# A change to a kernel

A Trainium2 kernel in raw Bass. Each change is traced through the code before it is run; then its result is given, and at the end why.

## The inputs

From the reference program:

~~~python
D_MODEL = 1024
BATCH = 1
SEQ = 1024
DEPTH = 1
DEC_BATCH = 8
DEC_SEQ = 1
PAST_LEN = 1024
PAGE_SIZE = 128
HEAD_DIM = 64
N_HEADS = 8
N_KV_HEADS = 2
GQA_GROUP = N_HEADS // N_KV_HEADS
WINDOW = 128
D_ATTN = N_HEADS * HEAD_DIM
D_KV = N_KV_HEADS * HEAD_DIM
D_LRU = 256
N_LRU_BLOCKS = 4
LRU_BLOCK = D_LRU // N_LRU_BLOCKS
LRU_CONV = 4
LRU_C = 8.0
D_SC = 256
SC_CONV = 3
D_MIX = D_ATTN + D_LRU + D_SC
D_IN = D_ATTN + 2 * D_KV + 2 * D_LRU + 3 * D_SC
D_FF = 2816
FFN_CONV = 3
EPS = 1e-6
kernel_name = "hymba_style_swa_rglru_shortconv_decoder_step"
_drawn_inputs = setup_inputs
def setup_inputs(seed: int = 0) -> dict:
    key = jax.random.key(seed)
    ks = jax.random.split(key, 32)
    nrm = jax.random.normal
    f32 = jnp.float32
    win = min(WINDOW, PAST_LEN)
    u = jax.random.uniform(ks[20], (DEPTH, D_LRU), f32, 0.9, 0.999)
    s = u ** (1.0 / LRU_C)
    lam = jnp.log(s) - jnp.log1p(-s)
    return {
        "x_prompt": nrm(ks[0], (BATCH, SEQ, D_MODEL), f32),
        "x_sample": nrm(ks[1], (DEC_BATCH, DEC_SEQ, D_MODEL), f32),
        "cache_k": nrm(ks[2], (DEPTH, DEC_BATCH, win, N_KV_HEADS, HEAD_DIM), f32),
        "cache_v": nrm(ks[3], (DEPTH, DEC_BATCH, win, N_KV_HEADS, HEAD_DIM), f32),
        "state_rglru": 0.5 * nrm(ks[4], (DEPTH, DEC_BATCH, D_LRU), f32),
        "state_lru_conv": 0.5 * nrm(ks[5], (DEPTH, DEC_BATCH, LRU_CONV - 1, D_LRU), f32),
        "state_sconv": 0.5 * nrm(ks[6], (DEPTH, DEC_BATCH, SC_CONV - 1, D_SC), f32),
        "state_ffn_conv": 0.5 * nrm(ks[7], (DEPTH, DEC_BATCH, FFN_CONV - 1, 2 * D_FF), f32),
        "g_mix": 1.0 + 0.02 * nrm(ks[8], (DEPTH, D_MODEL), f32),
        "w_in": nrm(ks[9], (DEPTH, D_MODEL, D_IN), f32) * D_MODEL ** -0.5,
        "sinks": 0.5 * nrm(ks[10], (DEPTH, N_HEADS), f32),
        "lru_conv_w": nrm(ks[11], (DEPTH, LRU_CONV, D_LRU), f32) * LRU_CONV ** -0.5,
        "lru_conv_b": 0.01 * nrm(ks[12], (DEPTH, D_LRU), f32),
        "lru_wa": nrm(ks[13], (DEPTH, N_LRU_BLOCKS, LRU_BLOCK, LRU_BLOCK), f32) * LRU_BLOCK ** -0.5,
        "lru_ba": 0.01 * nrm(ks[14], (DEPTH, D_LRU), f32),
        "lru_wi": nrm(ks[15], (DEPTH, N_LRU_BLOCKS, LRU_BLOCK, LRU_BLOCK), f32) * LRU_BLOCK ** -0.5,
        "lru_bi": 0.01 * nrm(ks[16], (DEPTH, D_LRU), f32),
        "lru_lambda": lam,
        "sc_conv_w": nrm(ks[17], (DEPTH, SC_CONV, D_SC), f32) * SC_CONV ** -0.5,
        "g_out": 1.0 + 0.02 * nrm(ks[18], (DEPTH, D_MIX), f32),
        "w_out": nrm(ks[19], (DEPTH, D_MIX, D_MODEL), f32) * D_MIX ** -0.5,
        "g_ffn": 1.0 + 0.02 * nrm(ks[21], (DEPTH, D_MODEL), f32),
        "w_up": nrm(ks[22], (DEPTH, D_MODEL, 2 * D_FF), f32) * D_MODEL ** -0.5,
        "ffn_conv_w": nrm(ks[23], (DEPTH, FFN_CONV, 2 * D_FF), f32) * FFN_CONV ** -0.5,
        "w_down": nrm(ks[24], (DEPTH, D_FF, D_MODEL), f32) * D_FF ** -0.5,
        "g_final": 1.0 + 0.02 * nrm(ks[25], (D_MODEL,), f32),
    }
def setup_inputs(seed=0):
    import zlib
    import numpy as np
    out = dict(_drawn_inputs(seed))
    spreads = {}
    factors = {'sinks': 8.0,
     'lru_ba': 8.0,
     'lru_bi': 8.0,
     'g_out': 29.919,
     'g_final': 21.907,
     'g_ffn': 7.19}
    for name, (base, spread) in spreads.items():
        noise = np.random.default_rng([zlib.crc32(name.encode()), seed]).standard_normal(out[name].shape)
        drawn = base * np.exp(spread * noise) if base else spread * noise
        out[name] = __import__('jax').numpy.asarray(drawn.astype(out[name].dtype))
    for name, factor in factors.items():
        out[name] = (out[name] * factor).astype(out[name].dtype)
    return out
~~~

## The kernel

This version passes the check below. Parts that the changes do not touch are left out, as marked.

~~~python
from contextlib import ExitStack
import numpy as np
import concourse.bass as bass
from concourse import mybir
F32 = mybir.dt.float32
F32R = mybir.dt.float32r
ALU = mybir.AluOpType
ACT = mybir.ActivationFunctionType
P = 128
D = 1024
KD = D // P
SEQ = 1024
NS = 8
T = SEQ + NS
NT = 3
TW = T // NT
LAST = TW - NS
HD = 64
G = 2
HG = 4
WIN = 128
NB = SEQ // WIN
FF = 2816
NF = FF // P
NG = NF // 2
EPS = 1e-6
SCALE = HD ** -0.5
MASKED = -1e30
C_LRU = 8.0
RAW, SPLIT = 3, 2
Z_SLOTS = 16
OUT_SLOT0 = Z_SLOTS
FFN_SLOT0 = OUT_SLOT0 + NT * KD
LOOP_SLOT0 = FFN_SLOT0 + 4
LOOPS = NG - 2
END_SLOT0 = LOOP_SLOT0 + 6 * LOOPS
LAST_SLOT0 = END_SLOT0 + 6
N_SLOTS = LAST_SLOT0 + 2
K_SLOT, LX_SLOTS, LG_SLOTS, V_SLOT, Q_SLOT0, SC_SLOTS, SU_SLOTS, SB_SLOT0 = 0, (1, 3), (2, 4), 5, 6, (10, 12), (11, 13), 14
Z_BLOCK = (0, 6, 7, 8, 9, 1, 2, 3, 4, 5, 10, 11, 13, 14, 12, 15)
FIRST_JOBS = tuple((s, t) for t in range(NT) for s in range(2))
FILL_JOB0 = NT * SC_SLOTS[0]
SB_JOB0 = NT * SB_SLOT0
X_SPLITS = NT * KD
OUT_JOB0 = NT * Z_SLOTS
FFN_JOB0 = OUT_JOB0 + NT * KD
LOOP_JOB0 = FFN_JOB0 + 12
END_JOB0 = LOOP_JOB0 + 12 * LOOPS
UNITS = NB * G
FILLS = NT * 6 * KD // UNITS
FIRST_FILLS = 4
SPLIT_AT = {0: 11, 2: 12, 5: 13, 8: 14, 9: 15, 12: OUT_SLOT0, 14: OUT_SLOT0 + 1}
X2_AT = {8: (0, 0, 1), 14: (0, 1, 3), 15: (0, 3, 5), 16: (0, 5, 7), 17: (0, 7, 8), 18: (1, 0, 2), 19: (1, 2, 4), 20: (1, 4, 6),
         21: (1, 6, 7), 22: (1, 7, 8)}
LO_AT = {9: 4, 12: 5, 15: 6, 18: 7, 21: 8, 24: 9, 27: 10}
PER_SLOT = 6
BLOCK_OF = (0, 2, 1, 3, 4, 5)
END_BLOCK_OF = (0, 1, 4, 5, 2, 3)
DOWN_SLOTS = (1, 3)
# ... lines 60 to 65 stand in the diff
    after, order = {}, []
    def put(place, name, reader):
        after.setdefault(place, []).append(name)
        order.append((name, reader))
    for t, j in enumerate((3, 5, 6)):
        put(j, ("norm", "x", t), "A")
    put(20, ("v", 0), "V")
    put(21, ("v", 1), "V")
    for t in range(NT):
        put(27 + t, ("norm", "B", t), "A")
    for i in range(UNITS):
        if i == 9:
            put(("early", i), ("norm", "A", 0), "A")
        if i >= 2:
            put(("step", i), ("pv", i - 2), "V")
        if i in (0, 2, 3):
            put(("step", i), ("sample", i), "V")
        if i == 13:
            put(("late", i), ("norm", "C", 0), "A")
    put(OUT_JOB0, ("pv", UNITS - 2), "V")
    put(OUT_JOB0, ("norm", "A", 1), "A")
    put(OUT_JOB0 + 1, ("pv", UNITS - 1), "V")
    for o, name in ((3, "C1"), (5, "A2"), (8, "C2"), (18, "X0")):
        put(OUT_JOB0 + o, ("norm", name[0], int(name[1])), "A")
    put(FFN_JOB0, ("norm", "X", 1), "A")
    put(FFN_JOB0 + 3, ("norm", "X", 2), "A")
    return after, order
AFTER, ORDER = pe_tasks()
TASK = {name: n for n, (name, _) in enumerate(ORDER)}
SIDE = [name for name, _ in ORDER if name[0] == "sample" or name in (("norm", "A", 0), ("norm", "C", 0), ("norm", "A", 1))]
MAIN = [name for name, _ in ORDER if name not in SIDE]
SQ_STEPS = (("x", 0), ("x", 1), ("x", 2), ("B", 0), ("A", 0), ("C", 0), ("A", 1), ("C", 1), ("A", 2), ("C", 2))
def last_job(s):
    if s < 2:
        return FIRST_JOBS.index((s, NT - 1))
    if s < SB_SLOT0:
        return NT * (s + 1) - 1
    if s < Z_SLOTS:
        return OUT_JOB0 - 2 + s - SB_SLOT0
    if s < FFN_SLOT0:
        return OUT_JOB0 + s - OUT_SLOT0
    if s < FFN_SLOT0 + 2:
        return FFN_JOB0 + 4 + s - FFN_SLOT0
    if s < LOOP_SLOT0:
        return FFN_JOB0 + NT * (s - FFN_SLOT0 + 1) - 1
    return LOOP_JOB0 + 12 * LOOPS - 1
# ... lines 112 to 138 left out
class Link:
    def __init__(self, eng, sem):
        self.eng, self.sem, self.n, self.i, self.per = eng, sem, 0, None, 0
    def __call__(self, ins):
        ins.then_inc(self.sem, 1)
        self.n += 1
        self.eng.wait_ge(self.sem, self.n if self.i is None else self.i * self.per + self.n)
# ... lines 146 to 150 left out
def build(nc, dram, outs):
    ctx = ExitStack()
    with ctx:
        def sb(name, shape, dt=F32):
            return ctx.enter_context(nc.sbuf_tensor(name, shape, dt))
        def sem(name):
            return ctx.enter_context(nc.semaphore(name))
# ... lines 158 to 173 left out
        rstd = zb[:, 10, :]
# ... lines 175 to 250 left out
        s_bc = xc[:, 488:520]
        s_q = xc[:, 520:520 + NS * 32].rearrange("p (b r) -> p b r", b=NS)
        s_q_own = xc[:, 520:520 + NS * 36].rearrange("p (b r) -> p b r", b=NS)[:, :, 0:HG]
        zflat = zb[:, 0:10, :].rearrange("p k t -> p (k t)")
        pad_g, pad_u = zflat[:, 0:PADC], zflat[:, PADC:2 * PADC]
        y_g, y_u = zflat[:, 2200:2200 + YC], zflat[:, 3300:3300 + YC]
        act_f = zflat[:, 4400:4400 + T]
        act_f2 = zflat[:, 6600:6600 + T]
        psum = ctx.enter_context(nc.psum_tensor("psum", [P, 8 * 512], F32))
        job_ps = [psum[:, 512 * b:512 * b + TW] for b in range(3)]
        down_ps = [psum[:, 512 * (3 + b):512 * (3 + b) + TW] for b in range(4)]
        first_ps = job_ps + down_ps[0:3]
        gate_ps = down_ps[0:3]
        score_ps = psum[:, 3 * 512:5 * 512].rearrange("p (c k) -> p c k", c=HG)
        trans_ps = psum[:, 5 * 512:7 * 512].rearrange("p (s q) -> p s q", s=2)
        task_ps = psum[:, 7 * 512:8 * 512]
        side_ps = psum[:, 2 * 512:3 * 512]
        raw_landed = [sem(f"raw_landed{r}") for r in range(RAW)]
        x_landed = [sem(f"x_landed{t}") for t in range(NT)]
        x0_landed = [sem(f"x0_landed{p}") for p in range(4)]
        x_back = [sem(f"x_back{m}") for m in range(KD)]
        const_landed = sem("const_landed")
        state_landed = sem("state_landed")
        gate_landed = sem("gate_landed")
        cache_landed = sem("cache_landed")
        gate_zeroed = sem("gate_zeroed")
        gates_done, gates_read = sem("gates_done"), sem("gates_read")
        a_scaled, b_scaled = sem("a_scaled"), sem("b_scaled")
        x2_hi_ready, x2_ready, x2_sq_ready, x2_added = sem("x2_hi_ready"), sem("x2_ready"), sem("x2_sq_ready"), sem("x2_added")
        w_hi_ready, w_lo_ready = sem("w_hi_ready"), sem("w_lo_ready")
        w0_hi_half, w0_lo_half = sem("w0_hi_half"), sem("w0_lo_half")
        h_hi_ready, h_ready = sem("h_hi_ready"), sem("h_ready")
        job_done, job_read = sem("job_done"), sem("job_read")
        task_done, read_a, read_v = sem("task_done"), sem("read_a"), sem("read_v")
        sq_ready, sq_sum_ready = sem("sq_ready"), sem("sq_sum_ready")
        consts_made = sem("consts_made")
        pe_link = sem("pe_link")
        v_link, a_link, p_link = sem("v_link"), sem("a_link"), sem("p_link")
        lam_ready, c8_ready = sem("lam_ready"), sem("c8_ready")
        scores_done, scores_read = sem("scores_done"), sem("scores_read")
        neg_max_ready, exp_done, probs_ready = sem("neg_max_ready"), sem("exp_done"), sem("probs_ready")
        trans_done, probs_t_ready = sem("trans_done"), sem("probs_t_ready")
        s_ready, s_neg_ready, s_exp_done = sem("s_ready"), sem("s_neg_ready"), sem("s_exp_done")
        xc_ready, decay_ready, bx_ready, root_done, gelu_done = sem("xc_ready"), sem("decay_ready"), sem("bx_ready"), sem("root_done"), sem("gelu_done")
        att_ready, b_ready, c_ready, ab_ready, cm_ready = sem("att_ready"), sem("b_ready"), sem("c_ready"), sem("ab_ready"), sem("cm_ready")
        scratch_free = sem("scratch_free")
# ... lines 297 to 306 stand in the diff
            return sq[:, g % 4, :]
        def f32(ap):
            return ap.bitcast(F32)
        block = ctx.enter_context(nc.Block())
        @block.sync
        def _(sp):
            w_dram = dram["w"]
            def load_slot(s, index, turn=None):
                if s >= RAW:
                    used = s - RAW + 1 if turn is None else turn * PER_SLOT + (s - RAW + 1)
                    sp.wait_ge(w_hi_ready, used)
                    sp.wait_ge(w_lo_ready, used)
                src = w_dram[index] if turn is None else w_dram[bass.ds(turn * PER_SLOT + index, 1)].rearrange("a p n -> (a p) n")
                sp.dma_start(raw[s % RAW][:, :], src).then_inc(raw_landed[s % RAW], 16)
            for p in range(4):
                k = slice(2 * p, 2 * p + 2)
                sp.dma_start(x_sb[:, k, tile(0)], dram["x"][:, k, tile(0)]).then_inc(x0_landed[p], 16)
                if p == 0:
                    load_slot(0, Z_BLOCK[0])
            load_slot(1, Z_BLOCK[1])
            for t in range(1, NT):
                sp.dma_start(x_sb[:, :, tile(t)], dram["x"][:, :, tile(t)]).then_inc(x_landed[t], 16)
            for s in range(2, Z_SLOTS):
                load_slot(s, Z_BLOCK[s])
                if s == 4:
                    sp.wait_ge(gate_zeroed, 1)
                    for b in range(4):
                        for w in range(2):
                            o = (b % 2) * HD
                            col = (w * 2 + b // 2) * P + o
                            sp.dma_start(gate_w[o:o + HD, col:col + HD], dram["gate_w"][w, b]).then_inc(gate_landed, 16)
                if s == 6:
                    sp.dma_start(ffn_st[:, :], dram["ffn_state"]).then_inc(state_landed, 16)
                    sp.dma_start(outs["k_old"], dram["k_keep"]).then_inc(stored, 16)
                    sp.dma_start(outs["v_old"], dram["v_keep"]).then_inc(stored, 16)
                if s == 9:
                    sp.wait_ge(job_read, NT * (V_SLOT + 1))
                    sp.dma_start(outs["k_new"], k_sb[:, SEQ - WIN:]).then_inc(kv_stored, 16)
                    sp.dma_start(outs["v_new"], vT[:, SEQ - WIN:]).then_inc(kv_stored, 16)
                if s == 10:
                    sp.wait_ge(b_ready, 2)
                    sp.dma_start(ck, dram["ck"]).then_inc(cache_landed, 16)
                    sp.dma_start(cv, dram["cv"]).then_inc(cache_landed, 16)
            for s in range(OUT_SLOT0, FFN_SLOT0 + RAW):
                load_slot(s, Z_SLOTS + (s - OUT_SLOT0) % KD if s < FFN_SLOT0 else s - OUT_SLOT0)
                if s == OUT_SLOT0 + 2:
                    sp.wait_ge(scratch_free, 1)
                    for m in range(FREE_EARLY[0]):
                        sp.dma_start(x_sb[:, m, :], dram["x"][:, m, :]).then_inc(x_back[m], 16)
                if s == OUT_SLOT0 + 3:
                    sp.wait_ge(task_done, done_at(("norm", "A", 1)))
                    for m in range(*FREE_EARLY):
                        sp.dma_start(x_sb[:, m, :], dram["x"][:, m, :]).then_inc(x_back[m], 16)
                    sp.wait_ge(job_read, OUT_JOB0)
                if OUT_SLOT0 + 4 <= s < OUT_SLOT0 + 4 + KD - FREE_EARLY[1]:
                    m = FREE_EARLY[1] + s - OUT_SLOT0 - 4
                    sp.dma_start(x_sb[:, m, :], dram["x"][:, m, :]).then_inc(x_back[m], 16)
                if s == OUT_SLOT0 + 8:
                    sp.wait_ge(stage_ready, 1)
                    for nm, src in (("h_last", h_stage), ("lru_state", lru_stage), ("sc_state", sc_stage)):
                        sp.dma_start(outs[nm], src[:, :, :]).then_inc(stored, 16)
            for s in range(FFN_SLOT0 + RAW, LOOP_SLOT0):
                load_slot(s, s - OUT_SLOT0)
            with sp.Fori(0, LOOPS) as i:
                for c in range(PER_SLOT):
                    load_slot(LOOP_SLOT0 + c, LOOP_SLOT0 + BLOCK_OF[c] - OUT_SLOT0, i)
            for c in range(PER_SLOT):
                load_slot(END_SLOT0 + c, END_SLOT0 + END_BLOCK_OF[c] - OUT_SLOT0)
            for s in range(LAST_SLOT0, N_SLOTS):
                load_slot(s, s - OUT_SLOT0)
            sp.wait_ge(act_split, NF + 2)
            sp.dma_start(outs["ffn_tail"], ffn_tail[:, :]).then_inc(stored, 16)
            sp.dma_start(outs["ffn_sample"], ffn_st[:, :]).then_inc(stored, 16)
            for n in range(4 * NT):
# ... lines 381 to 386 stand in the diff
            sp.wait_ge(kv_stored, 16 * 2)
            sp.wait_ge(stored, 16 * (7 + 4 * NT))
        @block.gpsimd
        def _(pool):
            link = Link(pool, p_link)
            nc.gpsimd.memset(ones[:, :], 1.0).then_inc(consts_made, 1)
            nc.gpsimd.memset(eps[:, :], EPS).then_inc(consts_made, 1)
            link(nc.gpsimd.memset(ident[:, :], 0.0))
            nc.gpsimd.affine_select(out=ident[:, :], in_=ident[:, :], compare_op=ALU.not_equal, fill=1.0,
                                    base=0, pattern=[[-1, P]], channel_multiplier=1).then_inc(consts_made, 1)
            link(nc.gpsimd.memset(half[:, :], 1.0))
            link(nc.gpsimd.affine_select(out=half[:, 0:1], in_=half[:, 0:1], compare_op=ALU.is_gt, fill=0.0,
                                         base=HD, pattern=[[0, 1]], channel_multiplier=-1))
            nc.gpsimd.affine_select(out=half[:, 1:2], in_=half[:, 1:2], compare_op=ALU.is_ge, fill=0.0,
                                    base=-HD, pattern=[[0, 1]], channel_multiplier=1).then_inc(consts_made, 1)
            def lo(s):
                pool.wait_ge(w_hi_ready, s + 1)
                nc.gpsimd.tensor_tensor(split_lo[split_of(s)][:, :], raw[s % RAW][:, :],
                                        f32(split_hi[split_of(s)][:, :]), ALU.subtract).then_inc(w_lo_ready, 1)
            pool.wait_ge(h_ready, X_SPLITS)
            pool.wait_ge(sq_ready, NT)
            link(nc.gpsimd.memset(mask, 0.0))
            link(nc.gpsimd.affine_select(out=mask[:, 0:WIN], in_=mask[:, 0:WIN], compare_op=ALU.is_ge, fill=MASKED,
                                         base=0, pattern=[[1, WIN]], channel_multiplier=-1))
            nc.gpsimd.affine_select(out=mask[:, WIN:], in_=mask[:, WIN:], compare_op=ALU.is_ge, fill=MASKED,
                                    base=0, pattern=[[-1, WIN]], channel_multiplier=1).then_inc(consts_made, 1)
# ... lines 413 to 422 stand in the diff
        @block.scalar
        def _(act):
            link = Link(act, a_link)
            def hi(s, turn=None):
                if turn is None and s >= END_SLOT0:
                    c = s - END_SLOT0
                    act.wait_ge(raw_landed[s % RAW], 16 * (s // RAW + 1))
                    if c < 6:
                        act.wait_ge(job_done, END_JOB0 - 3 + 3 * (c if c else 0))
                    else:
                        act.wait_ge(down_done, 24 * LOOPS + 12 * (c - 5))
                elif turn is None:
                    act.wait_ge(raw_landed[s % RAW], 16 * (s // RAW + 1))
                    before = split_before(s)
                    if before is not None:
                        act.wait_ge(job_done, last_job(before) + 1)
                else:
                    act.wait_ge(raw_landed[s % RAW], turn * (16 * PER_SLOT // RAW) + 16 * (s // RAW + 1))
                    c = s - LOOP_SLOT0 - SPLIT
                    if c in DOWN_SLOTS:
                        act.wait_ge(down_done, turn * 24 + 12 * (DOWN_SLOTS.index(c) + 1))
                    else:
                        act.wait_ge(job_done, turn * 12 + LOOP_JOB0 + JOBS_BY[c + 1])
                nc.scalar.activation(split_hi[split_of(s)][:, :], raw[s % RAW][:, :], ACT.Copy).then_inc(w_hi_ready, 1)
            def square(src, dst):
                nc.scalar.activation(dst, src, ACT.Square).then_inc(sq_ready, 1)
            def root(name, dst, width):
                act.wait_ge(task_done, done_at(name))
                nc.scalar.activation(dst, (side_ps if name in SIDE else task_ps)[:, 0:TW], ACT.Sqrt, bias=eps[:, 0:1],
                                     scale=1.0 / width).then_inc(read_a, 1)
            act.dma_start(const[:, :], dram["const"]).then_inc(const_landed, 16)
            act.wait_ge(consts_made, 2)
            nc.scalar.activation(small[:, 63:64], eps[:, 0:1], ACT.Sqrt)
            act.wait_ge(const_landed, 16)
            for t in range(NT):
                if t:
                    act.wait_ge(x_landed[t], 16)
                for k in range(KD):
                    if t == 0 and k % 2 == 0:
                        act.wait_ge(x0_landed[k // 2], 16)
                    nc.scalar.activation(h_hi[:, k, tile(t)], x_sb[:, k, tile(t)], ACT.Copy,
                                         scale=gain_mix[:, k:k + 1]).then_inc(h_hi_ready, 1)
                    if t == 0 and k == 1:
                        act.wait_ge(raw_landed[0], 16)
                        nc.scalar.activation(w_hi[0][:, 0:KD * P // 2], raw[0][:, 0:KD * P // 2], ACT.Copy).then_inc(w0_hi_half, 1)
                        nc.scalar.activation(w_hi[0][:, KD * P // 2:], raw[0][:, KD * P // 2:], ACT.Copy).then_inc(w_hi_ready, 1)
# ... lines 469 to 473 left out
            root(("norm", "x", 0), rstd[:, tile(0)], D)
# ... lines 475 to 477 left out
            root(("norm", "x", 1), rstd[:, tile(1)], D)
            root(("norm", "x", 2), rstd[:, tile(2)], D)
# ... lines 480 to 526 left out
            def probs_t_copy(u):
# ... lines 528 to 530 left out
                if u >= G:
                    nc.scalar.activation(probs_t[:, 0, :], trans_ps[:, 0, :], ACT.Copy)
                nc.scalar.activation(probs_t[:, 1, :], trans_ps[:, 1, :], ACT.Copy).then_inc(probs_t_ready, 1)
            def merged_ab(t):
# ... lines 535 to 537 left out
                for k in range(6):
                    ins = nc.scalar.activation(h_hi[:, k, tile(t)], zb[:, (k if k < 4 else k + 2), tile(t)], ACT.Copy)
# ... lines 540 to 553 left out
            def merged_c(t):
                act.wait_ge(cm_ready, t + 1)
                for k in range(2):
                    ins = nc.scalar.activation(h_hi[:, 6 + k, tile(t)], c_out[k][:, tile(t)], ACT.Copy)
                ins.then_inc(h_hi_ready, 1)
            def x2_hi(t, k0, k1):
# ... lines 560 to 563 left out
                for k in range(k0, k1):
                    act.wait_ge(job_read, OUT_JOB0 + KD * t + k + 1)
                    nc.scalar.activation(h_hi[:, k, tile(t)], x_sb[:, k, tile(t)], ACT.Copy,
# ... lines 567 to 601 left out
            for o in range(NT * KD):
# ... lines 603 to 623 left out
                if o == 18:
                    root(("norm", "X", 0), rstd[:, tile(0)], D)
            root(("norm", "X", 1), rstd[:, tile(1)], D)
            x2_hi(2, 0, KD)
            root(("norm", "X", 2), rstd[:, tile(2)], D)
# ... lines 629 to 631 left out
            def split_act(n, downs, i=None):
# ... lines 633 to 635 left out
                nc.scalar.activation(act_hi[n % 2][:, :], act_f, ACT.Copy).then_inc(act_hi_ready, 1)
# ... lines 637 to 652 left out
                silu(3, i)
            def split_end():
                act.wait_ge(act_ready, NF - 1)
                act.wait_ge(job_done, END_JOB0 + 12)
                nc.scalar.activation(h_hi[:, 0, :], act_f, ACT.Copy).then_inc(act_hi_ready, 1)
            def split_tile(t):
                act.wait_ge(act_ready, NF + t)
                nc.scalar.activation(h_hi[:, 1, tile(t)], act_f2[:, tile(t)], ACT.Copy).then_inc(act_hi_ready, 1)
            def fin_square(t, m):
                act.wait_ge(down_read, 24 * (LOOPS + 1) + KD * t + m + 1)
                g = fin_group(t, m)
                if (t, m) in FIN_ADDED:
                    n = FIN_ADDED.index((t, m))
                    if n >= 3:
                        act.wait_ge(fin_added, n - 2)
                    dst = job_ps[n % 3]
                else:
                    if g >= 4:
                        act.wait_ge(fin_sum_done, g - 3)
                    dst = fin_total(g)
                nc.scalar.activation(dst, x_sb[:, m, tile(t)], ACT.Square).then_inc(fin_sq_ready, 1)
            def fin_gain(t, m):
                act.wait_ge(fin_sq_ready, KD * t + m + 1)
                nc.scalar.activation(x_sb[:, m, tile(t)], x_sb[:, m, tile(t)], ACT.Copy,
                                     scale=gain_fin[:, m:m + 1]).then_inc(fin_gain_done, 1)
            def fin_root(t):
                act.wait_ge(fin_sum_done, sum(u <= t for u, _ in FIN_GROUPS))
                nc.scalar.activation(rstd[:, tile(t)], task_ps[:, 0:TW], ACT.Sqrt, bias=eps[:, 0:1],
                                     scale=1.0 / D).then_inc(fin_root_done, 1)
            hi(END_SLOT0 + 1)
            split_act(NF - 3, None)
            hi(END_SLOT0 + 2)
            silu(NF - 2)
            hi(END_SLOT0 + 3)
            hi(END_SLOT0 + 4)
            silu(NF - 1)
            nc.scalar.activation(small[:, 62:63], eps[:, 0:1], ACT.Sqrt)
            hi(END_SLOT0 + 5)
            split_end()
            for t in range(NT):
                split_tile(t)
            hi(LAST_SLOT0)
            hi(LAST_SLOT0 + 1)
            act.wait_ge(job_read, END_JOB0 + 12)
            for t in range(NT):
                for m in range(KD):
# ... lines 699 to 707 stand in the diff
            link = Link(dve, v_link)
            def sq_tree(which, t, n, sq):
                dve.wait_ge(sq_ready, SQ_STEPS.index((which, t)) + 1)
                while n > 2:
                    n //= 2
                    link(V.tensor_tensor(sq[:, 0:n, :], sq[:, 0:n, :], sq[:, n:2 * n, :], ALU.add))
                V.tensor_tensor(sq[:, 0, :], sq[:, 0, :], sq[:, 1, :], ALU.add).then_inc(sq_sum_ready, 1)
            def reciprocal(name, dst):
                dve.wait_ge(read_a, read_at(name))
                link(V.reciprocal(dst, dst))
            def w_lo_ffn(s, turn=None):
                dve.wait_ge(w_hi_ready, s + 1 if turn is None else turn * PER_SLOT + (s + 1))
                V.tensor_tensor(split_lo[split_of(s)][:, :], raw[s % RAW][:, :], f32(split_hi[split_of(s)][:, :]),
                                ALU.subtract).then_inc(w_lo_ready, 1)
            def samples(pad, k):
                return pad[:, SEQ + k - 1:SEQ + k - 1 + k * NS].rearrange("p (b k) -> p b k", b=NS)
            def x_split(t, ks):
                for k in ks:
                    dve.wait_ge(h_hi_ready, KD * t + k + 1)
                    V.scalar_tensor_tensor(out=h_lo[:, k, tile(t)], in0=x_sb[:, k, tile(t)],
                                           scalar=gain_mix[:, k:k + 1], in1=f32(h_hi[:, k, tile(t)]),
                                           op0=ALU.mult, op1=ALU.subtract).then_inc(h_ready, 1)
            def evac(j, dst, sample_dst=None):
                t = z_job(j)[1]
                dve.wait_ge(job_done, j + 1)
                src = first_ps[j] if j < len(FIRST_JOBS) else job_ps[t] if j < FILL_JOB0 else job_ps[(j - FILL_JOB0) % 2]
                scale = rstd[:, tile(t)]
                if sample_dst is None or t < NT - 1:
                    V.tensor_tensor(dst[:, tile(t)], src, scale, ALU.mult).then_inc(job_read, 1)
                else:
                    V.tensor_tensor(dst[:, t * TW:SEQ], src[:, 0:LAST], scale[:, 0:LAST], ALU.mult)
                    V.tensor_tensor(sample_dst, src[:, LAST:], scale[:, LAST:], ALU.mult).then_inc(job_read, 1)
            dve.wait_ge(const_landed, 16)
            V.scalar_tensor_tensor(out=lam_t[:, 0:2], in0=lru_lam, scalar=-1.0, in1=lru_lam, op0=ALU.mult, op1=ALU.max).then_inc(lam_ready, 1)
            x_split(0, range(2))
            h0_, h1_ = slice(0, KD * P // 2), slice(KD * P // 2, KD * P)
            dve.wait_ge(w0_hi_half, 1)
            V.tensor_tensor(w_lo[0][:, h0_], raw[0][:, h0_], f32(w_hi[0][:, h0_]), ALU.subtract).then_inc(w0_lo_half, 1)
            dve.wait_ge(w_hi_ready, 1)
            V.tensor_tensor(w_lo[0][:, h1_], raw[0][:, h1_], f32(w_hi[0][:, h1_]), ALU.subtract).then_inc(w_lo_ready, 1)
            x_split(0, range(2, 7))
            w_lo_ffn(1)
            x_split(0, range(7, KD))
            x_split(1, range(KD))
            sq_tree("x", 0, KD, sq_x[0])
            x_split(2, range(KD))
            reciprocal(("norm", "x", 0), rstd[:, tile(0)])
# ... lines 755 to 761 left out
            reciprocal(("norm", "x", 1), rstd[:, tile(1)])
            evac(2, k_sb)
            evac(3, x_pad[:, 3:])
            reciprocal(("norm", "x", 2), rstd[:, tile(2)])
# ... lines 766 to 825 left out
            def sc_conv(c, part):
# ... lines 827 to 842 left out
                if part == 2:
                    link(V.tensor_tensor(out, out, rstd, ALU.mult))
# ... lines 845 to 862 left out
            def rescale(u):
# ... lines 864 to 866 left out
                link(V.reciprocal(sums[b], sums[b]))
# ... lines 868 to 879 left out
            def sample_task(k):
# ... lines 881 to 892 left out
                if k == 1:
                    dve.wait_ge(s_exp_done, 1)
                    link(V.tensor_tensor(s_sum, s_sum, s_esink, ALU.add))
                    link(V.reciprocal(s_sum, s_sum))
# ... lines 897 to 910 left out
            for j in range(len(FIRST_JOBS), FILL_JOB0):
                s, t = z_job(j)
                if 28 <= j < 30:
                    reciprocal(("norm", "B", j - 28), rstd_b[:, tile(j - 28)])
# ... lines 915 to 920 left out
                elif s in LG_SLOTS:
                    evac(j, g_in[LG_SLOTS.index(s)])
                elif s == V_SLOT:
# ... lines 924 to 968 left out
            def sb_evac(n):
# ... lines 970 to 973 left out
                V.tensor_tensor(c_out[c][:, tile(t)], job_ps[(j - FILL_JOB0) % 2], y_c[c][:, tile(t)], ALU.mult).then_inc(job_read, 1)
# ... lines 975 to 1011 left out
            def out_evac(j):
# ... lines 1013 to 1015 left out
                V.tensor_tensor(x_sb[:, m, tile(t)], job_ps[(OUT_JOB0 + j) % 3], x_sb[:, m, tile(t)],
                                ALU.add).then_inc(job_read, 1)
            for i in range(UNITS):
# ... lines 1019 to 1021 left out
                if i == 0:
                    reciprocal(("norm", "B", NT - 1), rstd_b[:, tile(NT - 1)])
# ... lines 1024 to 1031 left out
                if i == 10:
                    reciprocal(("norm", "A", 0), rstd_a[0])
# ... lines 1034 to 1042 left out
                if i == 14:
                    reciprocal(("norm", "C", 0), rstd_c[0])
# ... lines 1045 to 1060 left out
            for o in range(NT * KD):
                if o == 0:
                    w_lo_ffn(OUT_SLOT0 + 2)
                elif o < NT * KD - 1:
# ... lines 1065 to 1070 left out
                if o == 0:
                    reciprocal(("norm", "A", 1), rstd_a[1])
# ... lines 1073 to 1081 left out
                if o == 4:
                    reciprocal(("norm", "C", 1), rstd_c[1])
# ... lines 1084 to 1086 left out
                if o == 7:
                    reciprocal(("norm", "A", 2), rstd_a[2])
                if o == 8:
                    a_scale(2)
                if o == 9:
                    reciprocal(("norm", "C", 2), rstd_c[2])
# ... lines 1093 to 1100 left out
                if o == 20:
                    reciprocal(("norm", "X", 0), rstd[:, tile(0)])
# ... lines 1103 to 1105 left out
            def ffn_evac(job, t, pad, i, ps=None):
                dve.wait_ge(job_done, job + 1 if i is None else i * 12 + (job + 1))
                src, scale = job_ps[t] if ps is None else ps, rstd[:, tile(t)]
# ... lines 1109 to 1140 left out
            reciprocal(("norm", "X", 1), rstd[:, tile(1)])
            carry_in(0, pad_g)
            carry_in(1, pad_u)
            for f in range(len(FIRST_JOBS)):
                s, t = FIRST_JOBS[f]
                if f == 4:
                    reciprocal(("norm", "X", 2), rstd[:, tile(2)])
# ... lines 1148 to 1165 left out
                carry_in(4, pad_g, i)
                ffn_evac(LOOP_JOB0, 0, pad_g, i)
                act_rest(1, i)
                ffn_evac(LOOP_JOB0 + 1, 1, pad_g, i)
                ffn_evac(LOOP_JOB0 + 2, 2, pad_g, i)
                for d in range(12):
                    down_evac(d, i)
                    if d == 2:
                        w_lo_ffn(LOOP_SLOT0 + 2, i)
                gate_half(2, i)
                w_lo_ffn(LOOP_SLOT0 + 3, i)
                carry_in(5, pad_u, i)
                for t in range(NT):
                    ffn_evac(LOOP_JOB0 + 3 + t, t, pad_u, i)
                for d in range(12, 24):
                    down_evac(d, i)
                    if d == 14:
                        w_lo_ffn(LOOP_SLOT0 + 4, i)
                up_half(2, i)
                w_lo_ffn(LOOP_SLOT0 + 5, i)
                carry_in(6, pad_g, i)
                ffn_evac(LOOP_JOB0 + 6, 0, pad_g, i)
                act_rest(2, i)
                ffn_evac(LOOP_JOB0 + 7, 1, pad_g, i)
                ffn_evac(LOOP_JOB0 + 8, 2, pad_g, i)
                gate_half(3, i)
                w_lo_ffn(LOOP_SLOT0 + 6, i)
                link.leave(LOOPS)
            def last_conv(t):
                c = 2 * NF - 1
                w = lambda k: ffn_cw[:, 3 * c + k:3 * c + k + 1]
                lo_, hi_ = t * TW, (t + 1) * TW if t < NT - 1 else YC
                n = slice(lo_, hi_)
                link(V.tensor_scalar(conv_tmp[:, n], pad_u[:, n], w(0), None, ALU.mult))
                link(V.scalar_tensor_tensor(out=conv_tmp[:, n], in0=pad_u[:, lo_ + 1:hi_ + 1], scalar=w(1),
                                            in1=conv_tmp[:, n], op0=ALU.mult, op1=ALU.add))
                end = min(hi_, SEQ)
                ins = V.scalar_tensor_tensor(out=yu_c[:, lo_:end], in0=pad_u[:, lo_ + 2:end + 2], scalar=w(2),
                                             in1=conv_tmp[:, lo_:end], op0=ALU.mult, op1=ALU.add)
                if t == NT - 1:
                    ins = V.scalar_tensor_tensor(out=yu_c[:, SEQ:], in0=samples(pad_u, 3)[:, :, 2], scalar=w(2),
                                                 in1=conv_tmp[:, SEQ + 2:YC:3], op0=ALU.mult, op1=ALU.add)
                link(ins)
            def last_down_evac(t, m):
                dve.wait_ge(down_done, 24 * (LOOPS + 1) + KD * t + m + 1)
                V.tensor_tensor(x_sb[:, m, tile(t)], down_ps[(KD * t + m) % 4], x_sb[:, m, tile(t)],
# ... lines 1212 to 1218 stand in the diff
                n = FIN_ADDED.index((t, m))
                dve.wait_ge(fin_sq_ready, KD * t + m + 1)
                if n:
                    dve.wait_ge(fin_added, n)
                total = fin_total(fin_group(t, m))
# ... lines 1224 to 1230 stand in the diff
                ffn_evac(END_JOB0 + 9 + t, t, pad_u, None)
                if t < NT - 1:
                    dve.wait_ge(job_read, END_JOB0 + 9 + t + 1)
                else:
                    V.tensor_copy(ffn_tail[:, 2 * (2 * NF - 1):], pad_u[:, SEQ:SEQ + 2])
                    V.tensor_copy(ffn_st[:, 16 * (2 * NF - 1):].rearrange("p (b k) -> p b k", b=NS), samples(pad_u, 3)[:, :, 1:3])
                last_conv(t)
                V.tensor_tensor(act_f2[:, tile(t)], yg_c[:, tile(t)], yu_c[:, tile(t)], ALU.mult).then_inc(act_ready, 1)
            def end_rest(t):
                dve.wait_ge(act_hi_ready, NF + t)
                V.tensor_tensor(h_lo[:, 1, tile(t)], act_f2[:, tile(t)], f32(h_hi[:, 1, tile(t)]), ALU.subtract).then_inc(act_split, 1)
            def end_down_evacs(lo, hi):
                for d in range(lo, hi):
                    down_evac(d + 24 * LOOPS)
            carry_in(2 * NF - 5, pad_u)
            for t in range(NT):
                ffn_evac(END_JOB0 - 3 + t, t, pad_u, None)
            up_half(NF - 3)
            w_lo_ffn(END_SLOT0 + 1)
            carry_in(2 * NF - 4, pad_g)
            ffn_evac(END_JOB0, 0, pad_g, None)
            act_rest(NF - 3)
            ffn_evac(END_JOB0 + 1, 1, pad_g, None)
            ffn_evac(END_JOB0 + 2, 2, pad_g, None)
            gate_half(NF - 2)
            w_lo_ffn(END_SLOT0 + 2)
            carry_in(2 * NF - 3, pad_u)
            for t in range(NT):
                ffn_evac(END_JOB0 + 3 + t, t, pad_u, None)
            up_half(NF - 2)
            w_lo_ffn(END_SLOT0 + 3)
            carry_in(2 * NF - 2, pad_g)
            for t in range(NT):
                ffn_evac(END_JOB0 + 6 + t, t, pad_g, None)
            w_lo_ffn(END_SLOT0 + 4)
            dve.wait_ge(act_ready, NF - 1)
            gate_half(NF - 1)
            carry_in(2 * NF - 1, pad_u)
            dve.wait_ge(silu_done, NF)
            for t in range(NT):
                end_u_tile(t)
            end_down_evacs(0, 4)
            w_lo_ffn(END_SLOT0 + 5)
            end_down_evacs(4, 7)
            dve.wait_ge(act_hi_ready, NF - 1)
            V.tensor_tensor(h_lo[:, 0, :], act_f, f32(h_hi[:, 0, :]), ALU.subtract).then_inc(act_split, 1)
            end_down_evacs(7, 9)
            end_rest(0)
            end_down_evacs(9, 12)
            end_rest(1)
            end_rest(2)
            end_down_evacs(12, 14)
            w_lo_ffn(LAST_SLOT0)
            end_down_evacs(14, 24)
            for t in range(NT):
                for m in range(KD):
                    last_down_evac(t, m)
                    if KD * t + m:
                        fin_add(*divmod(KD * t + m - 1, KD))
                    if t and m == 3:
# ... lines 1291 to 1297 stand in the diff
            mm = nc.tensor.matmul
            def passes(out, chunks):
                n = 3 * len(chunks)
                at = 0
                for wh, wl, xh, xl in chunks:
                    for a, b in ((wh, xh), (wh, xl), (wl, xh)):
                        ins = mm(out, a, b, start=(at == 0), stop=(at == n - 1))
                        at += 1
                return ins
            def wslot(s, k):
                cols = slice(k * P, (k + 1) * P)
                return split_hi[split_of(s)][:, cols], split_lo[split_of(s)][:, cols]
            def w_lo_wait(s, i):
                pe.wait_ge(w_lo_ready, s + 1 if i is None else i * PER_SLOT + (s + 1))
            def job(j, s, t, i=None):
                if i is None:
                    w_lo_wait(s, i)
                    pe.wait_ge(job_read, j - 5 if j in range(6, 9) or j in range(FFN_JOB0 + 6, FFN_JOB0 + 9) else j - 2)
                else:
                    w_lo_wait(s, i)
                    pe.wait_ge(job_read, i * 12 + (j - 2))
                return passes(job_ps[t], [(*wslot(s, k), h_hi[:, k, tile(t)], h_lo[:, k, tile(t)]) for k in range(KD)])
            def first_job(f, slot0, ready):
                s, t = FIRST_JOBS[f]
                halves = slot0 == 0 and f == 0
                if halves:
                    pe.wait_ge(w0_lo_half, 1)
                else:
                    w_lo_wait(slot0 + s, None)
                at = 0
                for k in range(KD):
                    if halves and k == KD // 2:
                        w_lo_wait(slot0 + s, None)
                    if s == 0:
                        pe.wait_ge(ready, KD * t + k + 1)
                    wh, wl = wslot(slot0 + s, k)
                    for a, b in ((wh, h_hi), (wh, h_lo), (wl, h_hi)):
                        ins = mm(first_ps[f], a, b[:, k, tile(t)], start=(at == 0), stop=(at == 3 * KD - 1))
                        at += 1
                return ins
            def gates(c, w):
                pe.wait_ge(xc_ready, c + 1)
                if c == 0 and w == 0:
                    pe.wait_ge(gate_landed, 16 * 8)
                for t in range(NT):
                    n = 6 * c + 3 * w + t
                    if n >= NT:
# ... lines 1345 to 1349 left out
            def fill(i, lo, hi):
                for chunk in range(FILLS * i + lo, FILLS * i + hi):
# ... lines 1352 to 1354 left out
                    out = job_ps[n % 2]
# ... lines 1356 to 1474 left out
            for j in range(NT * KD):
# ... lines 1476 to 1485 left out
                out = job_ps[J % 3]
# ... lines 1487 to 1528 left out
            def fin_sum(n):
# ... lines 1530 to 1534 left out
                if len(ms) > 1:
                    pe.wait_ge(fin_added, FIN_ADDED.index((t, m)) + 1)
# ... lines 1537 to 1631 left out
~~~

## The check

Each version is built for the chip and then run in the instruction-level simulator with its race detector on. The run must end, and the outputs must be finite and agree with the reference within bounds. A version can fail by a data race, a semaphore race, a deadlock, NaN or inf, wrong values, a read of memory that it has not written, or a refusal by the build. The simulator fills memory that was never written with NaN and refuses most reads of bytes that still belong to an earlier tile. The race detector takes semaphore waits and drains, with what follows from them, as order. Queue order serves between TensorE's matmuls and transposes, except in the row-tile case below; on another engine it does not order a compute instruction's write after an earlier compute instruction's read, whatever the distance. It also counts as data races, when nothing orders them, two engines on one PSUM bank and 32-partition quadrant, reads included; two matmuls from different row tiles of one tiling mode into one bank and quadrant; and two Pool instructions in which different Q7 cores both read or both write the same 16 partitions, the cores being counted from each operand's start partition. A wait on an engine's compute instruction covers its earlier compute instructions. Most reads of SBUF or PSUM bytes last written under another tensor's name are refused, padding included.

## Change 1, to the kernel above

~~~diff
--- before.py
+++ after.py
@@ -60,6 +60,7 @@
 JOBS_BY = (0, 3, 3, 6, 6, 9, 12)
 FIN_LAG = 3
 FIN_GROUPS = [(t, g) for t in range(NT) for g in ((range(4), range(4, 8)) if t < NT - 1 else (range(4), range(4, 7), range(7, 8)))]
+FIN_POOL = KD - 2
 FIN_ADDED = [(t, m) for t, g in FIN_GROUPS for m in g[1:]]
 assert T % NT == 0 and TW % 2 == 0 and TW >= 256 and (PER_SLOT % RAW, PER_SLOT % SPLIT) == (0, 0)
 def pe_tasks():
@@ -297,10 +298,11 @@
         conv_g_ready, silu_done, act_ready, act_hi_ready, act_split = sem("conv_g_ready"), sem("silu_done"), sem("act_ready"), sem("act_hi_ready"), sem("act_split")
         down_done, down_read = sem("down_done"), sem("down_read")
         fin_sq_ready, fin_added, fin_sum_done, fin_root_done = sem("fin_sq_ready"), sem("fin_added"), sem("fin_sum_done"), sem("fin_root_done")
-        fin_gain_done, fin_rstd_ready, y_ready, y_last_ready = sem("fin_gain_done"), sem("fin_rstd_ready"), sem("y_ready"), sem("y_last_ready")
+        fin_gain_done, fin_rstd_ready, fin_rstd_copied, y_ready, y_last_ready = sem("fin_gain_done"), sem("fin_rstd_ready"), sem("fin_rstd_copied"), sem("y_ready"), sem("y_last_ready")
         stage_ready, stored, kv_stored = sem("stage_ready"), sem("stored"), sem("kv_stored")
         def tile(t):
             return slice(t * TW, (t + 1) * TW)
+        fin_rstd = job_ps[0]
         def fin_group(t, m):
             return next(g for g, (u, ms) in enumerate(FIN_GROUPS) if u == t and m in ms)
         def fin_total(g):
@@ -381,6 +383,8 @@
                 t, m = n // 4, slice(n % 4 * 2, n % 4 * 2 + 2)
                 if t < NT - 1:
                     sp.wait_ge(y_ready, n + 1)
+                elif m.start >= FIN_POOL:
+                    sp.wait_ge(y_ready, 4 * (NT - 1) + (m.start - FIN_POOL) // 2 + 1)
                 else:
                     sp.wait_ge(y_last_ready, n % 4 + 1)
                 sp.dma_start(outs["y"][:, m, tile(t)], x_sb[:, m, tile(t)]).then_inc(stored, 16)
@@ -413,10 +417,14 @@
             nc.gpsimd.memset(gate_w, 0.0).then_inc(gate_zeroed, 1)
             pool.wait_ge(w_lo_ready, N_SLOTS - 1)
             lo(N_SLOTS - 1)
-            for t in range(NT - 1):
-                pool.wait_ge(fin_gain_done, KD * (t + 1))
-                pool.wait_ge(fin_rstd_ready, t + 1)
-                for m in range(KD):
+            for t in range(NT):
+                if t < NT - 1:
+                    pool.wait_ge(fin_gain_done, KD * (t + 1))
+                    pool.wait_ge(fin_rstd_ready, t + 1)
+                else:
+                    pool.wait_ge(fin_gain_done, KD * (NT - 1) + KD - FIN_POOL)
+                    pool.wait_ge(fin_rstd_copied, 1)
+                for m in range(0 if t < NT - 1 else FIN_POOL, KD):
                     ins = nc.gpsimd.tensor_tensor(x_sb[:, m, tile(t)], x_sb[:, m, tile(t)], rstd[:, tile(t)], ALU.mult)
                     if m % 2:
                         ins.then_inc(y_ready, 1)
@@ -699,9 +707,11 @@
                     fin_square(t, m)
                     if t and m == 2:
                         fin_root(t - 1)
-                    if t < NT - 1:
+                    if t < NT - 1 or m >= FIN_POOL:
                         fin_gain(t, m)
             fin_root(NT - 1)
+            act.wait_ge(fin_rstd_ready, NT)
+            nc.scalar.activation(rstd[:, tile(NT - 1)], fin_rstd, ACT.Copy).then_inc(fin_rstd_copied, 1)
         @block.vector
         def _(dve):
             V = nc.vector
@@ -1212,7 +1222,9 @@
                                 ALU.add).then_inc(down_read, 1)
             def fin_reciprocal(t):
                 dve.wait_ge(fin_root_done, t + 1)
-                V.reciprocal(rstd[:, tile(t)], rstd[:, tile(t)]).then_inc(fin_rstd_ready, 1)
+                if t == NT - 1:
+                    dve.wait_ge(fin_added, len(FIN_ADDED))
+                V.reciprocal(rstd[:, tile(t)] if t < NT - 1 else fin_rstd, rstd[:, tile(t)]).then_inc(fin_rstd_ready, 1)
             def fin_add(t, m):
                 if (t, m) not in FIN_ADDED:
                     return
@@ -1224,7 +1236,7 @@
                 V.tensor_tensor(total, job_ps[n % 3], total, ALU.add).then_inc(fin_added, 1)
             def fin_scale(t, m):
                 ins = V.scalar_tensor_tensor(out=x_sb[:, m, tile(t)], in0=x_sb[:, m, tile(t)], scalar=gain_fin[:, m:m + 1],
-                                             in1=rstd[:, tile(t)], op0=ALU.mult, op1=ALU.mult)
+                                             in1=fin_rstd, op0=ALU.mult, op1=ALU.mult)
                 if m % 2:
                     ins.then_inc(y_last_ready, 1)
             def end_u_tile(t):
@@ -1291,7 +1303,7 @@
                         fin_reciprocal(t - 1)
             fin_reciprocal(NT - 1)
             dve.wait_ge(fin_rstd_ready, NT)
-            for m in range(KD):
+            for m in range(FIN_POOL):
                 fin_scale(NT - 1, m)
         @block.tensor
         def _(pe):
~~~

### Trace

1. Hunks, in diff order.
- `FIN_POOL = KD - 2` is 6, a constant.
- New semaphore `fin_rstd_copied`, and `fin_rstd = job_ps[0]`: PSUM columns 0 to 343, bank 0, all 128 partitions, F32.
- Sync: the last y store (n = 11, m 6..7, t = 2) waits on `y_ready` instead of `y_last_ready`.
- Pool: the final loop gains t = 2, with m 6 and 7; its waits are `fin_gain_done` and `fin_rstd_copied`; it writes `x_sb` and increments `y_ready`.
- Scalar: `fin_gain(2, 6)` and `fin_gain(2, 7)` are added, then a wait on `fin_rstd_ready` and a Copy from `fin_rstd` to `rstd[:, tile(2)]`.
- Vector `fin_reciprocal`: for t = 2 it adds a wait on `fin_added` and writes `fin_rstd`.
- Vector `fin_scale`: `in1` becomes `fin_rstd`.
- Vector final loop: m runs 0..5.

2. Counts of `FIN_ADDED`. t = 0 gives m 1,2,3,5,6,7, six entries; t = 1 gives six; t = 2 has groups 0..3, 4..6, 7, giving m 1,2,3,5,6, five entries. The total is 17. The last entry is n = 16, (2, 6), in bank 16 % 3 = 1; n = 15, (2, 5), uses bank 0.

3. Can `dve.wait_ge(fin_added, len(FIN_ADDED))` hang? `fin_add(*divmod(KD * t + m - 1, KD))` runs one item behind. Its last call, at t = 2, m = 7, is for index 22 = (2, 6), which is n = 16 and raises the count to 17. It precedes `fin_reciprocal(NT - 1)` in the Vector stream. Item (2, 7) is in no add. The wait is met.

4. Is bank 0 quiet when the reciprocal writes it? Its users in this phase are `fin_square` with `dst = job_ps[n % 3]` (Scalar write) and `V.tensor_tensor(total, job_ps[n % 3], ...)` (Vector read). The Vector has waited for `fin_root_done` 3, whose Scalar instruction follows all squares, and for `fin_added` 17, which covers its own earlier reads. TensorE's last job into bank 0 was evacuated before `act.wait_ge(job_read, END_JOB0 + 12)`. The fin sums feed `task_ps`, bank 7, and the down outputs are banks 3 to 6. The write is ordered after everything printed.

5. Operand legality. Reciprocal writes F32 to PSUM, a 4-byte dtype. `fin_scale` takes one tensor input from PSUM, `in1`; `in0` and the scalar are SBUF. The PSUM page of the Trainium skill allows one PSUM tensor input. The Scalar Copy reads PSUM and writes SBUF. Pool touches only `x_sb` and `rstd`, both SBUF. Nothing here for the build to refuse.

6. Sync counts. For n = 11, m.start = 6, the wait is 4 * 2 + 0 + 1 = 9. Pool increments `y_ready` on odd m: 4 at t = 0, 4 at t = 1, 1 at (2, 7), making 9. For n = 8, 9, 10 the waits are `y_last_ready` 1, 2, 3, and `fin_scale` at m = 1, 3, 5 gives 3. The `stored` total is still 12 y stores. Counts agree.

7. Pool gain wait for t = 2: `KD * (NT - 1) + KD - FIN_POOL` is 16 + 2 = 18. Scalar's `fin_gain` runs 8 + 8 + 2 = 18 times. Pool then waits for `fin_rstd_copied` 1, incremented once by the Copy. The `rstd[:, tile(2)]` that Pool reads is therefore the copied reciprocal.

8. Does the Copy overwrite `rstd[:, tile(2)]` while the Vector's reciprocal still reads it? `act.wait_ge(fin_rstd_ready, NT)` needs 3, the completion of that very reciprocal. The write-after-read is ordered, as is the PSUM write before the Copy's read.

9. Could `fin_gain(2, 6)` clash on `x_sb`? It waits `fin_sq_ready` 16 + 6 + 1 = 23, its own square, which waited on `down_read` for that item. Vector no longer scales m 6 and 7, and Vector's scales of m 0..5 start after `fin_root_done` 3, so after their squares. The slices are disjoint between Pool and Vector.

10. Who is on bank 0 after the reciprocal completes? Scalar stream: `fin_root(NT - 1)`, `act.wait_ge(fin_rstd_ready, NT)`, then Copy with `fin_rstd` as input, reading bank 0 on four quadrants. Vector stream: `dve.wait_ge(fin_rstd_ready, NT)`, then `fin_scale(2, 0)` with `in1=fin_rstd`, also reading bank 0 on four quadrants. Both streams are released by the same value 3. Does anything order the Copy against the six scales? Only Pool waits on `fin_rstd_copied`; the Vector never does. `y_last_ready`, raised by m = 1, 3, 5, is waited on by Sync only. Neither direction has an edge.

11. Do two reads matter? The PSUM page says a ScalarE read with a VectorE read on one bank and quadrant raises `PSUM_COLLISION`, same bytes or not, and colliding readers mostly get wrong data. The check counts reads too. The pair of step 10 is unordered on every schedule.

12. Weighing: counts, legality and the remaining orders close. The Scalar Copy out of `fin_rstd` beside the Vector's `fin_scale` reads of it remains, with no wait between them. Values would otherwise be right, and nothing hangs. The forecast is a data race on PSUM bank 0, reported at the end of the kernel.

Verdict before the run: it fails with a data race (chance of passing: 4 in 100).

### Result

The version failed with a data race.

~~~text
PsumBankConflict: PSUM bank conflict (core 0): Activation READ(psum) and the earlier DVE READ(psum) both use PSUM bank 0, partitions 0-31, and nothing orders them: the earlier instruction is DVE instruction #1520 and engine Activation is only synchronized with DVE instructions through #1514.
Prior Instruction I-3003 : DVE TensorScalarPtr out=[dt.float32@x_sb_set+5848:[[8256, 128], [1, 344]]] in=[dt.float32@x_sb_set+5848:[[8256, 128], [1, 344]], dt.float32@const_set+29:[[292, 128], [1, 1]], dt.float32@psum_set:[[4096, 128], [1, 344]]] op0=AluOpType.mult reverse0=False op1=AluOpType.mult reverse1=False apply_transpose=False is_tensor_scalar_addr=False is_scalar_tensor_tensor=True is_tensor_tensor_scan=False negate_second_output=False  update:S[y_last_ready]++1
Current Instruction I-1171 : ACT Activation wait:S[fin_rstd_ready]>=3 out=[dt.float32@zb_set+11008:[[11352, 128], [1, 344]]] in=[dt.float32@psum_set:[[4096, 128], [1, 344]], 0, 1, 0] func=ActivationFunctionType.Copy  update:S[fin_rstd_copied]++1
~~~

## Trying a fix

Step 10 found it. The Activation READ is the Copy of fin_rstd; DVE #1520 is fin_scale(2, 5), since 5848 = 5 * 1032 + 688, and #1514 is the reciprocal. Vector must wait for fin_rstd_copied before its scales, which keeps the Copy and Pool's share.

~~~diff
--- before.py
+++ after.py
@@ -1304,4 +1304,5 @@
             fin_reciprocal(NT - 1)
             dve.wait_ge(fin_rstd_ready, NT)
+            dve.wait_ge(fin_rstd_copied, 1)
             for m in range(FIN_POOL):
                 fin_scale(NT - 1, m)
~~~

The Copy completes before any of the six scales reads bank 0, so the two engines no longer meet there. No cycle arises: the Copy needs only fin_rstd_ready 3, raised earlier in the Vector stream, and its single increment serves Pool and Vector alike. Buffers and other counts stay unchanged. The remaining risk is a second fault, hidden by the first, in Pool's new work on m 6 and 7 or in left-out users of bank 0. Chance of passing: 93 in 100.

The patched version passed the check.

The run confirms that the added wait closes the reported pair; the patched version was not run on a chip. It is a cure: all six scales read bank 0, so none is held without need. "Vector must wait" is too strong: Scalar could instead wait for `y_last_ready` 3 before the Copy. The printed lines show no second fault.

## Why change 1 failed

The rule is in the stated check and in the PSUM page of the Trainium skill: two engines on one bank and quadrant conflict, reads included. Before the change `fin_scale` took `in1=rstd[:, tile(t)]`, which is in SBUF, and Scalar had no Copy after the last root, so neither engine read bank 0 there.

On a chip (not run), overlapping reads raise `PSUM_COLLISION` and mostly return wrong data, by the PSUM page.

The trace in hindsight. The forecast was right. Step 10 decided it, with only Pool waiting on `fin_rstd_copied`; step 11 supplied the rule that reads count. Recounted: 6 + 6 + 5 = 17 entries in `FIN_ADDED`, a gain count of 18, and `y_ready` reaching 9 all hold. Step 4 rests partly on left-out TensorE lines for where the fin sums write; the printed `fin_root` reading `task_ps` makes bank 7 likely. The first result settles that the checker pairs two PSUM reads on bank 0. The patched version keeps the Pool part and passes with it.

To carry over. When a change moves a shared operand into PSUM, list every engine that reads or writes that bank after the producer's semaphore fires. Two readers on different engines that share a 32-partition quadrant of the bank need an order between them, by a wait or by what follows from other waits, even though neither writes the bank.
